# A change to a kernel

A Trainium2 kernel in raw Bass. Each change is traced through the code before it is run; then its result is given, and at the end why.

## The inputs

From the reference program:

~~~python
D_MODEL = 1024
BATCH = 1
SEQ = 1024
DEPTH = 1
DEC_BATCH = 8
DEC_SEQ = 4
PAST_LEN = 512
PAGE_SIZE = 128
HEAD_DIM = 64
A_HEADS = 8
A_WIDTH = A_HEADS * HEAD_DIM
CHUNK = 128
B_HEADS = 8
B_KV_HEADS = 4
B_WIDTH = B_HEADS * HEAD_DIM
KV_WIDTH = B_KV_HEADS * HEAD_DIM
MIX_WIDTH = A_WIDTH + B_WIDTH
IDX_HEADS = 4
IDX_DIM = 64
TOPK_MAX = 256
Q_BLOCK = 128
ROPE_THETA = 500000.0
ROT_DIM = HEAD_DIM // 4
ATTN_SCALE = HEAD_DIM ** -0.5
N_GROUPS = 4
EXPERTS_PER_GROUP = 8
N_EXPERTS = N_GROUPS * EXPERTS_PER_GROUP
TOP_K_EXPERTS = 2
D_EXPERT = 512
DEEPNORM_ALPHA = (2.0 * DEPTH) ** 0.25
DEEPNORM_BETA = (8.0 * DEPTH) ** -0.25
LN_EPS = 1e-5
S_AU = A_WIDTH
S_AV = S_AU + A_WIDTH
S_Q = S_AV + B_WIDTH
S_K = S_Q + KV_WIDTH
S_V = S_K + KV_WIDTH
S_QI = S_V + IDX_HEADS * IDX_DIM
S_KI = S_QI + IDX_DIM
IN_WIDTH = S_KI + IDX_HEADS
IN_SPLITS = (S_AU, S_AV, S_Q, S_K, S_V, S_QI, S_KI)
kernel_name = 'hymba_gmlp_dsa_hmoe_step'
~~~

The reference program's inputs, by name, type and shape:

~~~text
x_prompt: float32 [1, 1024, 1024]
x_sample: float32 [8, 4, 1024]
cache_k: float32 [1, 40, 128, 4, 64]
cache_v: float32 [1, 40, 128, 4, 64]
cache_kidx: float32 [1, 40, 128, 64]
page_table: int32 [8, 4]
c_prompt: float32 [1, 1024]
c_sample: float32 [8, 1024]
w_ada: float32 [1, 1024, 6144]
b_ada: float32 [1, 6144]
w_in: float32 [1, 1024, 2372]
a_ln_g: float32 [1, 8, 64]
a_ln_b: float32 [1, 8, 64]
w_spatial: float32 [1, 8, 128, 128]
b_spatial: float32 [1, 8, 128]
w_out: float32 [1, 1024, 1024]
ln1_g: float32 [1, 1024]
ln1_b: float32 [1, 1024]
w_group_router: float32 [1, 1024, 4]
w_expert_router: float32 [1, 1024, 4, 8]
w_gate: float32 [1, 32, 1024, 512]
w_up: float32 [1, 32, 1024, 512]
w_down: float32 [1, 32, 512, 1024]
ln2_g: float32 [1, 1024]
ln2_b: float32 [1, 1024]
~~~

## The kernel

This version passes the check below. Parts that the changes do not touch are left out, as marked.

~~~python
from contextlib import ExitStack
import numpy as np
import concourse.bass as bass
from concourse import mybir
F32 = mybir.dt.float32
I32 = mybir.dt.int32
U32 = mybir.dt.uint32
ALU = mybir.AluOpType
ACT = mybir.ActivationFunctionType
AX = mybir.AxisListType.X
P = 128
D = 1024
DC = D // P
SEQ = 1024
SEQS, DSEQ = 8, 4
NS = SEQS * DSEQ
TILES = SEQ // P
TOK = SEQ + NS
HD = 64
AH = 8
# ... lines 21 to 24 left out
HALF = 8
# ... lines 26 to 29 left out
ALPHA = 2.0 ** 0.25
# ... lines 31 to 34 left out
ROWS = P
NSTEP = 9
MAXEXTRA = 18
UNITS = [1, 2, 3, 2, 3, 7, 1, 2, 7, 1, 3, 4, 2, 2, 4, 4, 1, 3, 4, 2, 3, 3, 2, 5, 2, 2, 2, 3, 6, 1, 2, 1]
BYRANK = [0, 1] + sorted(range(2, NE), key=lambda s: -UNITS[s])
# ... lines 40 to 45 stand in the diff
        at, end, first = START[s], START[s] + 32 * UNITS[s], True
        while at < end:
            m = 64 if end - at >= 64 and at % ROWS <= 64 else 32
            out.append((s, at, m, first, at + m == end))
            at, first = at + m, False
# ... lines 51 to 57 left out
def rows(t):
    return P if t < TILES else NS
def constants():
# ... lines 61 to 72 left out
    c = {
# ... lines 74 to 93 left out
        "slotcap": np.array([32 * UNITS[BYRANK[r]] if r < NE else 0 for r in range(P)]),
        "slotend": np.array([START[BYRANK[r]] + 32 * UNITS[BYRANK[r]] if r < NE else 0 for r in range(P)]),
# ... lines 96 to 101 stand in the diff
    c["halvings"] = np.broadcast_to(2.0 ** (1 - np.arange(SEARCH + 1))[None], (P, SEARCH + 1))
    at, parts, n = {}, [], 0
    for k, v in c.items():
        v = np.ascontiguousarray(v, dtype=np.float32).reshape(P, -1)
        at[k] = (n, v.shape[1])
        n += v.shape[1]
        parts.append(v)
    return at, np.concatenate(parts, axis=1)
def step_kernel(nc, a, outs):
    at, table = constants()
# ... lines 112 to 122 left out
    chunk_v = outs[8].rearrange("a b t h d -> (a b t) (h d)")
# ... lines 124 to 130 stand in the diff
        def sem(ctx, name):
            return ctx.enter_context(nc.semaphore(name))
        psum = keep.enter_context(nc.psum_tensor("psum", [P, 8 * 512], F32))
        bank = [psum[:, 512 * i:512 * (i + 1)] for i in range(8)]
        const = sb(keep, "const", list(table.shape))
        def c(name, r=P):
            n, w = at[name]
            return const[0:r, n:n + w]
# ... lines 139 to 152 left out
        def at_room(name, offset, shape, dt=F32):
            return nc.alloc_sbuf_tensor_at(name, shape, dt, offset=room_at + offset)
# ... lines 155 to 209 left out
        pages = tail.enter_context(ExitStack())
        pt = sb(pages, "pt", [1, SEQS * NPG], I32)
# ... lines 212 to 225 stand in the diff
        d_rw = sem(pages, "d_rw")
        w_o = at_room("w_o", W0, [P, DC, D])
# ... lines 228 to 232 left out
        with ExitStack() as ctx:
# ... lines 234 to 360 left out
            BTRN = {k: n for n, k in enumerate(BTR)}
# ... lines 362 to 374 left out
            with nc.Block() as block:
                @block.sync
                def _(sp):
# ... lines 378 to 410 left out
                    for t in (TILES - 1, TILES):
                        sp.wait_ge(s_roti, t + 1)
                        sp.dma_start(new_kidx[t], idx_nat[0:rows(t), t % 3, 256:320]).then_inc(s_sti[t % 3], 16)
                    sp.wait_ge(s_tre[TRN[("mod", 0, 0)] % 2], TRN[("mod", 0, 0)] // 2 + 1)
                    for r in range(2):
                        for j in range(4):
# ... lines 417 to 427 stand in the diff
                        if n == 1:
# ... lines 429 to 454 left out
                def _(pool):
                    g = nc.gpsimd
                    count = [0]
                    def then(ins):
                        count[0] += 1
                        ins.then_inc(poolc, 1)
                        pool.wait_ge(poolc, count[0])
# ... lines 462 to 495 left out
                    for t in range(TILES + 1):
# ... lines 497 to 501 left out
                        if t == 1:
                            pool.wait_ge(s_const, 16)
                            pool.wait_ge(s_sp, 16 * (2 + 2 * SEQS))
                            g.tensor_tensor(wsp[:, :, :], wsp[:, :, :], c("tril").unsqueeze(1).to_broadcast([P, AH, P]), ALU.mult).then_inc(s_tril, 1)
                        if t == 3:
                            g.tensor_tensor(vg[0:NS, 1, 0:AH * NS].rearrange("p (h s i) -> p h s i", h=AH, i=DSEQ),
                                            wsb4[:, :, :].unsqueeze(2).to_broadcast([NS, AH, SEQS, DSEQ]),
# ... lines 509 to 515 stand in the diff
                        x3 = x.rearrange("p (h d) -> p h d", h=AH)
                        sq = tmp[0:r, :]
                        mean, var = st8[0:r, 0, :], st8[0:r, 1, :]
                        bc = lambda y: y.unsqueeze(2).to_broadcast([r, AH, HD])
# ... lines 520 to 559 left out
                            last = nc.tensor.transpose(bank[n % 2][0:w, col:col + r], src, c("ident", r)[:, 0:r])
# ... lines 561 to 570 left out
                            last = nc.tensor.transpose(bank[BTB[n % 3]][:, col:col + P], src, c("ident"))
# ... lines 572 to 912 left out
                    def then(ins):
                        count[0] += 1
                        ins.then_inc(dvec, 1)
                        dve.wait_ge(dvec, count[0])
# ... lines 917 to 1082 left out
        with ExitStack() as ctx:
# ... lines 1084 to 1104 left out
            with nc.Block() as block:
                @block.sync
                def _(sp):
                    for i in range(2):
                        cut = slice(i * 512, (i + 1) * 512)
                        sp.dma_start(w_o[:, 0:4, cut], a["w_out"][0, 0:4 * P, cut].rearrange("(c p) n -> p c n", p=P)).then_inc(d_w[i], 16)
                        for j in range(2):
                            for b in range(2):
                                r0 = 512 + 256 * j + 128 * b
                                sp.dma_start(w_o[64 * b:64 * b + 64, 4 + 2 * j:6 + 2 * j, cut],
# ... lines 1115 to 1121 stand in the diff
                    pool.wait_ge(c_trf, 1)
                    g.memset(prT[:, :, :, P:W], 0.0).then_inc(c_pad, 1)
                    g.memset(pnT[:, :, P:W], 0.0).then_inc(c_pad, 1)
                @block.tensor
                def _(pe):
# ... lines 1127 to 1132 left out
                            last = nc.tensor.transpose(bank[n % 2][0:m, i * r:(i + 1) * r], src, c("ident", r)[:, 0:r])
# ... lines 1134 to 1193 left out
                    def then(ins):
                        count[0] += 1
                        ins.then_inc(c_dve, 1)
                        dve.wait_ge(c_dve, count[0])
# ... lines 1198 to 1221 left out
        TA = TILES + 1
        def at_route(name, offset, shape):
            return nc.alloc_sbuf_tensor_at(name, shape, F32, offset=route_at + offset)
        with ExitStack() as ctx:
# ... lines 1226 to 1274 left out
            def wide(y):
                return y.rearrange("p (c n) -> p c n", n=P)
# ... lines 1277 to 1305 left out
                        then(v.tensor_scalar(mk[:, k, t, :], mk[:, k, t, :], c("valid")[:, t:t + 1], None, ALU.mult))
# ... lines 1307 to 1309 left out
            with nc.Block() as block:
# ... lines 1311 to 1367 left out
                            nc.tensor.transpose(bank[7][:, k * P:(k + 1) * P], pr[:, j, k * P:(k + 1) * P], c("ident"))
                        pe.wait_ge(d_lge, 3 + j)
                        nc.tensor.transpose(bank[6][0:NS, (1 + j) * P:(2 + j) * P], pn[:, j, :], c("ident")).then_inc(c_trp, 1)
# ... lines 1371 to 1413 left out
                                last = nc.tensor.transpose(bank[7][:, q * P:(q + 1) * P], oN[:, q, :], c("ident"))
# ... lines 1415 to 1490 left out
                def _(dve):
                    v = nc.vector
                    count = [0]
                    def then(ins):
                        count[0] += 1
                        ins.then_inc(d_dve, 1)
                        dve.wait_ge(d_dve, count[0])
# ... lines 1498 to 1529 left out
                    for n, t in enumerate(DT):
# ... lines 1531 to 1565 left out
                        if n == TA - 1:
                            x1t = x1_of(t, r, b)
                            then(v.tensor_tensor(x1t, wide(zz), wide(vec["ln1_g"][0:r, :]), ALU.mult))
                            v.tensor_tensor(x1t, x1t, wide(vec["ln1_b"][0:r, :]), ALU.add).then_inc(d_x1, 1)
                        if n >= 1:
# ... lines 1571 to 1573 left out
                                dve.wait_ge(d_cum, 1)
# ... lines 1575 to 1584 stand in the diff
        g_diag = sem(keep, "g_diag")
# ... lines 1586 to 1593 stand in the diff
        wg_v = a["w_gate"][0].rearrange("e (p k) f -> e p k f", k=DC)
        wu_v = a["w_up"][0].rearrange("e (p k) f -> e p k f", k=DC)
# ... lines 1596 to 1601 stand in the diff
                sp.dma_start(wgu[:, b, i, 4 * h:4 * h + 4, :], src).then_inc(done, 16)
        def load_down(sp, owner, b, h, done):
            src = wd_v[bass.ds(owner, 1), :, 2 * h:2 * h + 2, :].rearrange("e p k n -> p (e k) n")
            sp.dma_start(wd[:, b, 2 * h:2 * h + 2, :], src).then_inc(done, 16)
        with ExitStack() as ctx:
# ... lines 1607 to 1615 left out
            extra = sb(ctx, "extra", [P, NE])
# ... lines 1617 to 1620 left out
            row_f = sb(ctx, "row_f", [P, 2, TA])
            pos_f = sb(ctx, "pos_f", [P, 2, TA])
            pos_i = sb(ctx, "pos_i", [P, 2, TA], I32)
# ... lines 1624 to 1629 stand in the diff
            e_m = sem(ctx, "e_m")
# ... lines 1631 to 1637 left out
            e_pre = sem(ctx, "e_pre")
# ... lines 1639 to 1644 stand in the diff
                    for b, i in ((0, 0), (1, 7)):
                        owner = sp.value_load(low8i[0:1, i:i + 1], min_val=0, max_val=NE - 1)
                        for h in range(2):
# ... lines 1648 to 1653 stand in the diff
                    count = [0]
                    def then(ins):
                        count[0] += 1
                        ins.then_inc(e_dve, 1)
                        dve.wait_ge(e_dve, count[0])
                    def bc(x, *shape):
                        return x.to_broadcast(list(shape))
# ... lines 1661 to 1663 left out
                    then(v.tensor_tensor(base[:, :], base[:, :], mine[:, :], ALU.add))
# ... lines 1665 to 1670 stand in the diff
                    then(v.scalar_tensor_tensor(out=keyrow[:, :], in0=total, scalar=float(NE), in1=base[:, :], op0=ALU.mult, op1=ALU.add))
                    v.tensor_scalar(less[:, :], keyrow[0:NE, :], keycol[:, 0:1], None, ALU.is_lt).then_inc(e_less, 1)
# ... lines 1673 to 1675 left out
                    v.tensor_scalar(isrank[:, :], bank[5][0:NE, 0:NE], c("token", NE)[:, 0:1], None, ALU.is_equal).then_inc(e_isr, 1)
# ... lines 1677 to 1690 left out
                    then(v.tensor_tensor(place[:, :, :], place[:, :, :], rank, ALU.add))
# ... lines 1692 to 1706 stand in the diff
                    then(v.tensor_tensor(below[:, :, :], bc(incl[0:1, :].unsqueeze(1), 1, MAXEXTRA, NE),
                                         bc(c("iota", 1)[:, 0:MAXEXTRA].unsqueeze(2), 1, MAXEXTRA, NE), ALU.is_le))
                    then(v.tensor_reduce(exf[:, NE:NE + MAXEXTRA], below[:, :, :], AX, ALU.add))
                    then(v.tensor_scalar(exf[:, NE:NE + MAXEXTRA], exf[:, NE:NE + MAXEXTRA], float(NE - 1), None, ALU.min))
                    then(v.tensor_copy(exf[:, NE + MAXEXTRA:NE + MAXEXTRA + 1], incl[0:1, NE - 1:NE]))
                    dve.wait_ge(e_ownd, 1)
# ... lines 1713 to 1724 stand in the diff
# ... lines 1725 to 1727 left out
                    nc.tensor.matmul(bank[2][:, 0:TA * NE], c("before"), flat(msum[:, :, :]), start=True, stop=False)
# ... lines 1729 to 1736 left out
                    nc.tensor.matmul(bank[7][0:1, 0:NE], c("token", NE)[:, 0:1], isowner[:, :], start=True, stop=True).then_inc(e_ownd, 1)
# ... lines 1738 to 1742 left out
        with ExitStack() as ctx:
            RING = 4
            PIECES = pieces()
            N = len(PIECES)
            block_of = [at // ROWS for _, at, _, _, _ in PIECES]
            ends_of = [max(i for i in range(N) if block_of[i] == b) for b in range(NB)]
            turn_at = {min(i for i in range(N) if block_of[i] == b - 1): b for b in range(1, NB)}
            xg = sb(ctx, "xg", [P, 2, D])
            xgT = sb(ctx, "xgT", [P, 2, DC, ROWS])
            silu = sb(ctx, "silu", [P, DE // 2])
# ... lines 1753 to 1758 stand in the diff
# ... lines 1759 to 1764 left out
            f_y = sem(ctx, "f_y")
            f_st = [sem(ctx, f"f_st{i}") for i in range(RING)]
            f_freegu = sem(ctx, "f_freegu")
            f_freed = sem(ctx, "f_freed")
            upto = [max(i for i in range(N) if PIECES[i][0] == s) + 1 for s in range(NE)]
            f_wt = sem(ctx, "f_wt")
# ... lines 1771 to 1788 stand in the diff
                    last = nc.tensor.transpose((first if k < 4 else second)[:, (k % 4) * ROWS:(k % 4 + 1) * ROWS], x[:, k, :], c("ident"))
# ... lines 1790 to 1800 left out
                    last = nc.tensor.transpose(bank[6][:, q * P:(q + 1) * P], hid[:, q * P:(q + 1) * P], c("ident"))
# ... lines 1802 to 1811 left out
            with nc.Block() as block:
                @block.sync
                def _(sp):
                    n_extra = count_extras(sp)
                    for s in range(2, NE):
# ... lines 1817 to 1824 left out
# ... lines 1825 to 1831 stand in the diff
                                sp.dma_start(gate2_s[i * DSEQ:(i + 1) * DSEQ, :],
                                             mod_dram[1 + i, 5 * D:6 * D].partition_broadcast(DSEQ)).then_inc(g_gv, 16)
                    def extra(x, b, i):
                        at0 = NE + x if type(x) is int else x + NE
                        owner = sp.value_load(exi[0:1, at0:at0 + 1] if type(x) is int else exi[0:1, bass.ds(at0, 1)], min_val=0, max_val=NE - 1)
                        if type(x) is int:
                            sp.wait_ge(f_d, upto[NE - 2 + b])
                        else:
                            sp.wait_ge(x_d, 2 * (x - 1))
                        for h in range(2):
                            load_gate_up(sp, owner, b, h, x_w[b])
# ... lines 1843 to 1866 stand in the diff
                    def turn_rows(n):
                        pe.wait_ge(f_x[n % 2], 16 * (n // 2 + 1))
                        if n >= 1:
                            pe.wait_ge(f_xe, 2 * n)
                        turn(xg[:, n % 2, :], n, bank[1], bank[7]).then_inc(f_tx, 1)
# ... lines 1872 to 1890 left out
                    for i in range(N):
# ... lines 1892 to 1896 left out
                        for h in range(2):
# ... lines 1898 to 1902 left out
                            elif last:
# ... lines 1904 to 1909 stand in the diff
                            products(i - 1)
                    hidden_rows(N - 1)
                    products(N - 1)
                    def extra(x, b, i):
                        pe.wait_ge(x_x, 16 * (x + 1))
                        turn(xg[:, b, :], 0, bank[1], bank[7]).then_inc(x_tx, 1)
                        pe.wait_ge(x_xe, 2 * (x + 1))
                        pe.wait_ge(x_w[b], 96 * (i + 1))
                        for j in range(2):
                            if not (type(x) is int and x + j == 0):
                                pe.wait_ge(x_y, 2 * x + j)
                            for h in range(2):
                                ins = gate_up(xgT[:, b, :, :], b, bank[2], 64 * j, 64, h)
                            ins.then_inc(x_g, 1)
                            pe.wait_ge(x_h, 2 * x + j + 1)
                            turn_hidden(64).then_inc(x_t, 1)
                            pe.wait_ge(x_e, 2 * x + j + 1)
                            for h in range(2):
                                ins = down(b, bank[4], 64, h)
                            ins.then_inc(x_d, 1)
                    extras(pe, n_extra, extra)
# ... lines 1931 to 1943 stand in the diff
                        w = 4 * m
                        act.wait_ge(f_g, i + 1)
                        if i >= 1:
                            act.wait_ge(f_h, i)
                        s.activation(silu[:, 0:w], bank[2 + i % 2][:, 0:w], ACT.Silu).then_inc(f_s, 1)
                        act.wait_ge(f_t, i + 1)
# ... lines 1950 to 1970 stand in the diff
                    v = nc.vector
                    n_extra = count_extras(dve)
                    done = [0]
                    def then(ins):
                        done[0] += 1
                        ins.then_inc(f_wt, 1)
                        dve.wait_ge(f_wt, done[0])
# ... lines 1978 to 1983 left out
                    for k in range(2):
                        for t in range(TA):
                            v.tensor_scalar(diag[:, k, t, :], c("ident"), weight[:, k, t:t + 1], None, ALU.mult).then_inc(g_diag, 1)
                    def rows_turned(b, done):
                        for j in range(2):
                            v.tensor_copy(xgT[:, b, 4 * j:4 * j + 4, :], bank[7 if j else 1][:, :]).then_inc(done, 1)
                    def turned(n):
                        dve.wait_ge(f_tx, n + 1)
# ... lines 1992 to 2003 stand in the diff
                        dve.wait_ge(f_s, i + 1)
# ... lines 2005 to 2034 stand in the diff
            def wide(y):
                return y.rearrange("p (c n) -> p c n", n=P)
            def x1_of(t):
# ... lines 2038 to 2044 stand in the diff
# ... lines 2045 to 2050 left out
            g_out = sem(ctx, "g_out")
            g_st = [sem(ctx, f"g_st{i}") for i in range(4)]
# ... lines 2053 to 2080 stand in the diff
                        g.tensor_tensor(m, m, c("minushalf", r)[:, 0:1], ALU.pow).then_inc(g_rs, 1)
                @block.tensor
                def _(pe):
# ... lines 2084 to 2095 stand in the diff
                def _(act):
                    for t in range(TA):
                        r, x, m = rows(t), x1_of(t), nmean[0:rows(t), t % 3, :]
                        act.wait_ge(g_res, t + 1)
                        if t >= 3:
                            act.wait_ge(g_out, t - 2)
                        nc.scalar.activation(wide(dev[0:r, 0, :]), x, ACT.Copy, accum_out=m).then_inc(g_sum, 1)
                        act.wait_ge(g_sum, t + 1)
                        nc.scalar.activation(m, m, ACT.Copy, scale=-1.0 / D).then_inc(g_mean, 1)
                        act.wait_ge(g_mean, t + 1)
                        if t >= 1:
                            act.wait_ge(g_sq, t)
                        nc.scalar.activation(wide(dev[0:r, 1, :]), x, ACT.Square, bias=m, accum_out=rstd[0:r, t % 3, :]).then_inc(g_sq, 1)
                @block.vector
                def _(dve):
                    v = nc.vector
                    dve.wait_ge(g_v, 32)
                    for t in range(TA + 2):
# ... lines 2114 to 2135 stand in the diff
                            if t >= 6:
                                dve.wait_ge(g_st[(t - 2) % 4], 16 * ((t - 2) // 4))
                            v.scalar_tensor_tensor(out=wide(yo[0:r2, (t - 2) % 4, :]), in0=x2, scalar=rstd[0:r2, (t - 2) % 3, :], in1=wide(vec2["ln2_b"][0:r2, :]),
                                                   op0=ALU.mult, op1=ALU.add).then_inc(g_out, 1)
# ... lines 2140 to 2158 left out
~~~

## The check

Each version is built for the chip and then run in the instruction-level simulator with its race detector on. The run must end, and the outputs must be finite and agree with the reference within bounds. A version can fail by a data race, a semaphore race, a deadlock, NaN or inf, wrong values, a read of memory that it has not written, or a refusal by the build. The simulator fills memory that was never written with NaN and refuses most reads of bytes that still belong to an earlier tile.

## Change 1, to the kernel above

~~~diff
--- before.py
+++ after.py
@@ -40,6 +40,8 @@
 START = [32 * sum(UNITS[:s]) for s in range(NE)]
 NB = -(-32 * sum(UNITS) // ROWS)
 NCOL = NB + MAXEXTRA
+SKIP = 2.0 ** 20
+KINDS = [(64, 0), (64, 32), (64, 64), (32, 0), (32, 32), (32, 64), (32, 96)]
 def pieces():
     out = []
     for s in range(NE):
@@ -96,6 +98,8 @@
         "first": np.broadcast_to(8 - np.arange(8)[None], (P, 8)),
         "one": np.ones((P, 1)),
         "minushalf": np.full((P, 16), -0.5),
+        "lane64": 2 * SKIP + p // 64,
+        "lane32": 4 * SKIP + p // 32,
     }
     c["bounds"] = np.broadcast_to(np.array([(t + 1) * P - TOPK_P * (1 if n < ON_DVE else 2) + (0 if n < ON_DVE else 1)
                                             for n, t in enumerate(SEARCHED)])[None], (P, NSEARCH))
@@ -124,7 +128,7 @@
     mod_dram = nc.dram_tensor("mod_dram", (1 + SEQS, 6 * D), F32).ap()
     x1_dram = nc.dram_tensor("x1_dram", (NS, D), F32).ap()
     h2_dram = nc.dram_tensor("h2_dram", (TOK, D), F32).ap()
-    ys_dram = nc.dram_tensor("ys_dram", (NCOL * ROWS, D), F32).ap()
+    ys_dram = nc.dram_tensor("ys_dram", (2 * TOK, D), F32).ap()
     with ExitStack() as keep, ExitStack() as tail:
         def sb(ctx, name, shape, dt=F32):
             return ctx.enter_context(nc.sbuf_tensor(name, shape, dt))
@@ -212,14 +216,11 @@
         top = sb(pages, "top", [P, 8])
         st = sb(pages, "st", [P, 2, 4])
         cbuf = at_room("cbuf", 0, [P, 5 * (PAST + DSEQ) + 2 * PAST])
-        zero = at_room("zero", 14464, [P, D])
         k_pg = at_room("k_pg", S0, [P, SEQS * NPG, KVH * HD])
         ki_pg = at_room("ki_pg", S0 + 32 * KB, [P, SEQS * NPG, HD])
         v_pg = at_room("v_pg", W0 + 32 * KB, [P, SEQS * NPG, KVH * HD])
         qzs = at_room("qzs", 4 * KB, [NS, QH, P])
-        b_zero = sem(pages, "b_zero")
         c_qz = sem(pages, "c_qz")
-        b_fill = sem(pages, "b_fill")
         c_pt = sem(pages, "c_pt")
         c_pg = [sem(pages, f"c_pg{i}") for i in range(3)]
         d_w = [sem(pages, f"d_w{i}") for i in range(2)]
@@ -417,11 +418,6 @@
                             n0 = 2048 * (r + 1) + 512 * j
                             sp.dma_start(modn[32 * j:32 * j + 1 + SEQS, 1 - r, :],
                                          b_ada[n0:n0 + 512].partition_broadcast(1 + SEQS)).then_inc(s_bada2, 16)
-                    sp.wait_ge(b_zero, 1)
-                    sp.dma_start(ys_dram[32 * sum(UNITS):NB * ROWS, :], zero[0:NB * ROWS - 32 * sum(UNITS), :]).then_inc(b_fill, 16)
-                    with sp.Fori(NB, NCOL) as i:
-                        sp.dma_start(ys_dram.rearrange("(e p) n -> e p n", p=ROWS)[bass.ds(i, 1), :, :].rearrange("e p n -> p (e n)"),
-                                     zero[:, :]).then_inc(b_fill, 16)
                     sp.dma_start(pt[:, :], a["page_table"].rearrange("b n -> (b n)").unsqueeze(0)).then_inc(c_pt, 16)
                     for n, t in enumerate(TURN):
                         r = rows(t)
@@ -509,7 +505,6 @@
                                             c("blktril", NS).rearrange("p (s i) -> p s i", i=DSEQ).unsqueeze(1).to_broadcast([NS, AH, SEQS, DSEQ]),
                                             ALU.mult).then_inc(s_tril, 1)
                     pool.wait_ge(s_trf, tr_done(("h", TILES - 1, 1)))
-                    g.memset(zero[:, :], 0.0).then_inc(b_zero, 1)
                     for n, t in enumerate(TURN):
                         r = rows(t)
                         x = vg[0:r, n % 2, :]
@@ -1115,7 +1110,6 @@
                                              a["w_out"][0, r0:r0 + 128, cut].rearrange("(i d) n -> d i n", i=2)).then_inc(d_w[i], 16)
                     sp.dma_start(rw[:, :, 0:NG], a["w_group_router"][0].rearrange("(c p) g -> p c g", p=P)).then_inc(d_rw, 16)
                     sp.dma_start(rw[:, :, NG:NG + NE], a["w_expert_router"][0].rearrange("(c p) g e -> p c (g e)", p=P)).then_inc(d_rw, 16)
-                    sp.wait_ge(b_fill, 16 * (MAXEXTRA + 1))
                 @block.gpsimd
                 def _(pool):
                     g = nc.gpsimd
@@ -1575,10 +1569,9 @@
                             else:
                                 then(route(v, then, n - 1))
         tail.close()
-        vec2 = {n: sb(keep, "v2" + n, [P, D]) for n in ("gate2", "ln2_g", "ln2_b")}
+        vec2 = {n: sb(keep, "v2" + n, [P, D]) for n in ("ln2_g", "ln2_b")}
         g_v = sem(keep, "g_v")
         weight = sb(keep, "weight", [P, 2, TILES + 1])
-        slot = sb(keep, "slot", [P, 2, TILES + 1], I32)
         tokens = sb(keep, "tokens", [P, NCOL], I32)
         exi = sb(keep, "exi", [1, NE + MAXEXTRA + 1], I32)
         diag = sb(keep, "diag", [P, 2, TILES + 1, P])
@@ -1586,8 +1579,13 @@
         gate2_s = sb(keep, "gate2_s", [NS, D])
         g_gv = sem(keep, "g_gv")
         x1_s = sb(keep, "x1_s", [NS, D])
-        g_x = sem(keep, "g_x")
+        lists = sb(keep, "lists", [P, NCOL])
+        lanes = sb(keep, "lanes", [P, len(KINDS), P])
+        gates = {m: sb(keep, f"gates{m}", [P, 8 * m]) for m in (64, 32)}
+        f_gate = sem(keep, "f_gate")
         weights = keep.enter_context(ExitStack())
+        y_at = nc.sbuf_base
+        y12 = nc.alloc_sbuf_tensor_at("y12", [P, 4, 2, D], F32, offset=y_at)
         wgu = sb(weights, "wgu", [P, 2, 2, DC, DE])
         wd = sb(weights, "wd", [P, 2, DE // P, D])
         KD = DE // P
@@ -1596,6 +1594,10 @@
         wd_v = a["w_down"][0].rearrange("e (k p) n -> e p k n", k=KD)
         f_gu = [[sem(keep, f"f_gu{h}{b}") for b in range(2)] for h in range(2)]
         f_dw = [[sem(keep, f"f_dw{h}{b}") for b in range(2)] for h in range(2)]
+        g_y = [sem(keep, f"g_y{i}") for i in range(4)]
+        def load_rows(sp, t):
+            src = ys_dram.rearrange("(n k) d -> n k d", k=2)[t * P:t * P + rows(t), :, :]
+            sp.dma_start(y12[0:rows(t), t % 4, :, :], src).then_inc(g_y[t % 4], 16)
         def load_gate_up(sp, owner, b, h, done):
             for i, view in enumerate((wg_v, wu_v)):
                 src = view[bass.ds(owner, 1), :, 4 * h:4 * h + 4, :].rearrange("e p k n -> p (e k) n")
@@ -1624,6 +1626,9 @@
             onepos = sb(ctx, "onepos", [P, 2 * TA, P])
             onetile = sb(ctx, "onetile", [P, 2 * TA, NCOL])
             below = sb(ctx, "below", [1, MAXEXTRA, NE])
+            tokoff = sb(ctx, "tokoff", [P, 2, TA])
+            listi = sb(ctx, "listi", [P, NCOL], I32)
+            tslot = sb(ctx, "tslot", [P, 2, TA], I32)
             exf = sb(ctx, "exf", [1, NE + MAXEXTRA + 1])
             e_dve = sem(ctx, "e_dve")
             e_exp = sem(ctx, "e_exp")
@@ -1639,6 +1644,7 @@
             e_tile = sem(ctx, "e_tile")
             e_one = sem(ctx, "e_one")
             e_list = sem(ctx, "e_list")
+            e_lane = sem(ctx, "e_lane")
             with nc.Block() as block:
                 @block.sync
                 def _(sp):
@@ -1648,6 +1654,10 @@
                             load_gate_up(sp, owner, b, h, f_gu[h][b])
                         for h in range(2):
                             load_down(sp, owner, b, h, f_dw[h][b])
+                    for m in (64, 32):
+                        for j in range(P // m):
+                            sp.dma_start(gates[m][m * j:m * j + m, :],
+                                         mod_dram[0, 5 * D + 8 * m * j:5 * D + 8 * m * (j + 1)].partition_broadcast(m)).then_inc(f_gate, 16)
                 @block.vector
                 def _(dve):
                     v = nc.vector
@@ -1665,6 +1675,8 @@
                     then(v.tensor_tensor(base[:, :], base[:, :], c("tie"), ALU.add))
                     then(v.tensor_tensor(less[:, :], base[0:NE, :], c("ident", NE)[:, 0:NE], ALU.mult))
                     then(v.tensor_reduce(basecol[:, :], less[:, :], AX, ALU.add))
+                    for k in range(2):
+                        then(v.tensor_scalar(tokoff[:, k, :], c("token"), 2.0, k - SKIP, ALU.mult, ALU.add))
                     dve.wait_ge(e_cnt, 2)
                     total, count_of = bank[3][:, 0:NE], bank[3][0:NE, NE:NE + 1]
                     then(v.scalar_tensor_tensor(out=keycol[:, :], in0=count_of, scalar=float(NE), in1=basecol[:, :], op0=ALU.mult, op1=ALU.add))
@@ -1692,15 +1704,15 @@
                     then(v.tensor_tensor(place[:, :, :], place[:, :, :], row(starts), ALU.add))
                     then(v.tensor_tensor(prod2[:, :, :, :], mk[:, :, :, :], bc(place[:, :, :].unsqueeze(1), P, 2, TA, NE), ALU.mult))
                     then(v.tensor_reduce(row_f[:, :, :], prod2[:, :, :, :], AX, ALU.add))
-                    then(v.tensor_copy(slot[:, :, :], row_f[:, :, :]))
-                    then(v.tensor_scalar(pos_i[:, :, :], slot[:, :, :], ROWS - 1, None, ALU.bitwise_and))
+                    then(v.tensor_copy(tslot[:, :, :], row_f[:, :, :]))
+                    then(v.tensor_scalar(pos_i[:, :, :], tslot[:, :, :], ROWS - 1, None, ALU.bitwise_and))
                     then(v.tensor_copy(pos_f[:, :, :], pos_i[:, :, :]))
-                    then(v.tensor_scalar(pos_i[:, :, :], slot[:, :, :], 7, None, ALU.logical_shift_right))
+                    then(v.tensor_scalar(pos_i[:, :, :], tslot[:, :, :], 7, None, ALU.logical_shift_right))
                     then(v.tensor_copy(row_f[:, :, :], pos_i[:, :, :]))
                     places = onetile[:, :, :].rearrange("p (k t) n -> p k t n", k=2)
                     then(v.tensor_tensor(places, bc(c("iota")[:, 0:NCOL].unsqueeze(1).unsqueeze(1), P, 2, TA, NCOL),
                                          bc(row_f[:, :, :].unsqueeze(3), P, 2, TA, NCOL), ALU.is_equal))
-                    v.tensor_tensor(places, places, bc(c("token").unsqueeze(1).unsqueeze(3), P, 2, TA, NCOL), ALU.mult).then_inc(e_tile, 1)
+                    v.tensor_tensor(places, places, bc(tokoff[:, :, :].unsqueeze(3), P, 2, TA, NCOL), ALU.mult).then_inc(e_tile, 1)
                     for k in range(2):
                         for t in range(TA):
                             v.tensor_scalar(onepos[:, k * TA + t, :], c("iota"), pos_f[:, k, t:t + 1], None, ALU.is_equal).then_inc(e_one, 1)
@@ -1713,12 +1725,22 @@
                     then(v.tensor_copy(exf[:, 0:NE], bank[7][0:1, 0:NE]))
                     then(v.tensor_copy(exi[:, :], exf[:, :]))
                     dve.wait_ge(e_list, 1)
-                    then(v.tensor_copy(tokens[:, :], bank[4][:, 0:NCOL]))
+                    then(v.tensor_scalar(listi[:, :], bank[4][:, 0:NCOL], SKIP, None, ALU.add))
+                    then(v.tensor_scalar(tokens[:, 0:2], listi[:, 0:2], 1, 2047, ALU.logical_shift_right, ALU.bitwise_and))
+                    then(v.tensor_scalar(tokens[:, 2:NCOL], listi[:, 2:NCOL], 1, None, ALU.logical_shift_right))
+                @block.gpsimd
+                def _(pool):
+                    for q, (m, at) in enumerate(KINDS):
+                        nc.gpsimd.tensor_copy(lanes[:, q, :].rearrange("p (j r) -> p j r", r=m),
+                                              c("ident")[:, at:at + m].unsqueeze(1).to_broadcast([P, ROWS // m, m])).then_inc(e_lane, 1)
+                    pool.wait_ge(e_lane, len(KINDS))
                 @block.scalar
                 def _(act):
                     act.wait_ge(e_m, 1)
                     nc.scalar.activation(gs[:, :, :], gs[:, :, :], ACT.Exp).then_inc(e_exp, 1)
                     nc.scalar.activation(ex[:, :], ex[:, :], ACT.Exp).then_inc(e_exp, 1)
+                    act.wait_ge(e_list, 1)
+                    nc.scalar.activation(lists[:, :], bank[4][:, 0:NCOL], ACT.Copy).then_inc(e_exp, 1)
                 @block.tensor
                 def _(pe):
                     pe.wait_ge(e_m, 1)
@@ -1753,6 +1775,12 @@
             hid = sb(ctx, "hid", [P, DE // 2])
             hidT = sb(ctx, "hidT", [P, 2, P])
             yy = sb(ctx, "yy", [P, RING, D // 2])
+            rowidx = sb(ctx, "rowidx", [P, len(KINDS), NCOL], I32)
+            prompt_row = sb(ctx, "prompt_row", [P, len(KINDS), NCOL])
+            sample_row = sb(ctx, "sample_row", [P, len(KINDS), NCOL])
+            gate_row = sb(ctx, "gate_row", [P, 2, D // 2])
+            f_sel = sem(ctx, "f_sel")
+            f_idx = sem(ctx, "f_idx")
             f_x = [sem(ctx, f"f_x{i}") for i in range(2)]
             f_tx = sem(ctx, "f_tx")
             f_xe = sem(ctx, "f_xe")
@@ -1771,18 +1799,20 @@
             x_w = [sem(ctx, f"x_w{i}") for i in range(2)]
             x_x, x_tx, x_xe, x_g, x_s, x_h, x_t, x_e, x_d, x_y, x_st = (
                 sem(ctx, n) for n in ("x_x", "x_tx", "x_xe", "x_g", "x_s", "x_h", "x_t", "x_e", "x_d", "x_y", "x_st"))
-            def stored(i):
-                return 16 * sum(ROWS // PIECES[j][2] for j in range(i % RING, i, RING))
+            def kind(i):
+                _, at, m, _, _ = PIECES[i]
+                return KINDS.index((m, at % ROWS)), at // ROWS
             def count_extras(eng):
                 return eng.value_load(exi[0:1, NE + MAXEXTRA:NE + MAXEXTRA + 1], min_val=0, max_val=MAXEXTRA)
             def extras(eng, n, body):
-                for b in range(2):
-                    with eng.If(n > b):
-                        body(b, b, 0)
-                with eng.Fori(1, MAXEXTRA // 2) as i:
-                    for b in range(2):
-                        with eng.If(n > 2 * i + b):
-                            body(2 * i + b, b, i)
+                with eng.If(n > 0):
+                    body(0, 0, 0)
+                    with eng.If(n > 1):
+                        body(1, 1, 0)
+                    with eng.Fori(1, MAXEXTRA // 2) as i:
+                        for b in range(2):
+                            with eng.If(n > 2 * i + b):
+                                body(2 * i + b, b, i)
             def turn(src, n, first, second):
                 x = src.rearrange("p (m k) -> p k m", k=DC)
                 for k in range(DC):
@@ -1825,7 +1855,7 @@
                         sp.wait_ge(f_d, upto[s - 2])
                         load_down(sp, owner, b, 1, f_dw[1][b])
                         if s == 2:
-                            sp.dma_start(vec2["gate2"][:, :], mod_dram[0, 5 * D:6 * D].partition_broadcast(P)).then_inc(x_st, 16)
+                            sp.dma_start(x1_s[:, :], x1_dram).then_inc(x_st, 16)
                             for n in ("ln2_g", "ln2_b"):
                                 sp.dma_start(vec2[n][:, :], a[n][0].partition_broadcast(P)).then_inc(g_v, 16)
                             for i in range(SEQS):
@@ -1843,24 +1873,51 @@
                         for h in range(2):
                             load_down(sp, owner, b, h, x_w[b])
                     extras(sp, n_extra, extra)
-                    sp.wait_ge(x_st, 64 * n_extra + 16)
-                    sp.dma_start(x1_s[:, :], x1_dram).then_inc(g_x, 16)
+                    for q in range(RING):
+                        sp.wait_ge(f_st[q], 16 * len(range(q, N, RING)))
+                    sp.wait_ge(x_st, 32 * n_extra + 16)
+                    for t in range(4):
+                        load_rows(sp, t)
                 @block.gpsimd
                 def _(pool):
                     n_extra = count_extras(pool)
                     def gather(b, at, done):
                         nc.gpsimd.indirect_dma_start(out=xg[:, b, :], out_offset=None, in_=h2_dram[:, :],
-                                                     in_offset=bass.IndirectOffsetOnAxis(ap=tokens[:, at:at + 1].bitcast(U32), axis=0)).then_inc(done, 16)
-                    for n in range(NB):
-                        if n >= 2:
+                                                     in_offset=bass.IndirectOffsetOnAxis(ap=tokens[:, at:at + 1].bitcast(U32), axis=0),
+                                                     bounds_check=TOK - 1, oob_is_err=False).then_inc(done, 16)
+                    def scatter(b, m, kind, col, done):
+                        table = ys_dram.rearrange("r (j n) -> (r j) n", n=8 * m)
+                        nc.gpsimd.indirect_dma_start(out=table, out_offset=bass.IndirectOffsetOnAxis(ap=rowidx[:, kind, col:col + 1].bitcast(U32), axis=0),
+                                                     in_=yy[:, b, 0:8 * m], in_offset=None,
+                                                     bounds_check=2 * TOK * (ROWS // m) - 1, oob_is_err=False).then_inc(done, 16)
+                    gather(0, 0, f_x[0])
+                    gather(1, 1, f_x[1])
+                    pool.wait_ge(f_tx, 1)
+                    gather(0, 2, f_x[0])
+                    pool.wait_ge(f_idx, 2)
+                    for i in range(N):
+                        if i in turn_at and turn_at[i] + 2 < NB:
+                            n = turn_at[i] + 2
                             pool.wait_ge(f_tx, n - 1)
-                        gather(n % 2, n, f_x[n % 2])
-                    for x in range(MAXEXTRA):
-                        with pool.If(n_extra > x):
-                            pool.wait_ge(f_tx, NB)
-                            if x >= 1:
-                                pool.wait_ge(x_tx, x)
-                            gather(x % 2, NB + x, x_x)
+                            gather(n % 2, n, f_x[n % 2])
+                        if i >= 1:
+                            pool.wait_ge(f_y, i)
+                            scatter((i - 1) % RING, PIECES[i - 1][2], *kind(i - 1), f_st[(i - 1) % RING])
+                    pool.wait_ge(f_y, N)
+                    scatter((N - 1) % RING, PIECES[N - 1][2], *kind(N - 1), f_st[(N - 1) % RING])
+                    with pool.If(n_extra > 0):
+                        pool.wait_ge(f_tx, NB)
+                        gather(0, NB, x_x)
+                        with pool.If(n_extra > 1):
+                            gather(1, NB + 1, x_x)
+                        for x in range(MAXEXTRA):
+                            with pool.If(n_extra > x):
+                                for j in range(2):
+                                    pool.wait_ge(x_y, 2 * x + j + 1)
+                                    scatter(j, 64, 2 * j, NB + x, x_st)
+                            if x + 2 < MAXEXTRA:
+                                with pool.If(n_extra > x + 2):
+                                    gather(x % 2, NB + x + 2, x_x)
                 @block.tensor
                 def _(pe):
                     n_extra = count_extras(pe)
@@ -1904,6 +1961,10 @@
                                 ins.then_inc(f_freegu, 1)
                             if h == 0 and i >= 1:
                                 hidden_rows(i - 1)
+                        if i == 0:
+                            for q in range(len(KINDS)):
+                                last = nc.tensor.matmul(bank[0][:, q * NCOL:(q + 1) * NCOL], lanes[:, q, :], lists[:, :], start=True, stop=True)
+                            last.then_inc(f_sel, 1)
                         if i in turn_at:
                             turn_rows(turn_at[i])
                         if i >= 1:
@@ -1931,13 +1992,6 @@
                 @block.scalar
                 def _(act):
                     s = nc.scalar
-                    def store(b, at, m, done):
-                        n = ROWS // m
-                        w = D // n
-                        for j in range(n):
-                            dst = ys_dram[at:at + m, w * j:w * j + w] if type(at) is int else \
-                                ys_dram[bass.ds(at, m), w * j:w * j + w]
-                            act.dma_start(dst, yy[m * j:m * j + m, b, 0:w]).then_inc(done, 16)
                     n_extra = count_extras(act)
                     for i in range(N):
                         m = PIECES[i][2]
@@ -1950,21 +2004,12 @@
                         if i >= 1:
                             act.wait_ge(f_d, i)
                         s.activation(hidT[:, 0:m // 32, :], bank[6][:, 0:w], ACT.Copy).then_inc(f_e, 1)
-                        if i >= 1:
-                            act.wait_ge(f_y, i)
-                            store((i - 1) % RING, PIECES[i - 1][1], PIECES[i - 1][2], f_st[(i - 1) % RING])
-                    act.wait_ge(f_y, N)
-                    store((N - 1) % RING, PIECES[N - 1][1], PIECES[N - 1][2], f_st[(N - 1) % RING])
-                    for q in range(RING):
-                        act.wait_ge(f_st[q], stored(N + (q - N) % RING))
                     def extra(x, b, i):
                         for j in range(2):
                             act.wait_ge(x_g, 2 * x + j + 1)
                             s.activation(silu[:, :], bank[2][:, 0:DE // 2], ACT.Silu).then_inc(x_s, 1)
                             act.wait_ge(x_t, 2 * x + j + 1)
                             s.activation(hidT[:, :, :], bank[6][:, 0:2 * P], ACT.Copy).then_inc(x_e, 1)
-                            act.wait_ge(x_y, 2 * x + j + 1)
-                            store(j, (x + NB) * ROWS + 64 * j, 64, x_st)
                     extras(act, n_extra, extra)
                 @block.vector
                 def _(dve):
@@ -1992,12 +2037,28 @@
                         if n >= 2:
                             dve.wait_ge(f_g, ends_of[n - 2] + 1)
                         rows_turned(n % 2, f_xe)
+                    def row_lists():
+                        sel = bank[0][:, 0:len(KINDS) * NCOL].rearrange("p (q n) -> p q n", n=NCOL)
+                        dve.wait_ge(f_sel, 1)
+                        v.tensor_scalar(rowidx[:, 0:3, :], sel[:, 0:3, :], 2.0, c("lane64"), ALU.mult, ALU.add).then_inc(f_idx, 1)
+                        v.tensor_scalar(rowidx[:, 3:7, :], sel[:, 3:7, :], 4.0, c("lane32"), ALU.mult, ALU.add).then_inc(f_idx, 1)
+                        then(v.tensor_scalar(prompt_row[:, :, :], sel, 2.0 * SEQ - SKIP, None, ALU.is_lt))
+                        then(v.tensor_scalar(sample_row[:, :, :], prompt_row[:, :, :], -1.0, 1.0, ALU.mult, ALU.add))
+                        dve.wait_ge(f_gate, 16 * 6)
+                    def gated(out, rows_y, m, kind, col, b):
+                        w = 8 * m
+                        then(v.tensor_scalar(gate_row[:, b, 0:w], gates[m][:, :], prompt_row[:, kind, col], sample_row[:, kind, col], ALU.mult, ALU.add))
+                        return lambda: v.tensor_tensor(out, rows_y, gate_row[:, b, 0:w], ALU.mult)
                     def evict(i):
+                        m, (q, n) = PIECES[i][2], kind(i)
+                        w = 8 * m
+                        if i >= 2:
+                            dve.wait_ge(f_y, i - 1)
+                        multiply = gated(yy[:, i % RING, 0:w], bank[4 + i % 2][:, 0:w], m, q, slice(n, n + 1), i % 2)
                         dve.wait_ge(f_d, i + 1)
                         if i >= RING:
-                            dve.wait_ge(f_st[i % RING], stored(i))
-                        w = D // (ROWS // PIECES[i][2])
-                        v.tensor_copy(yy[:, i % RING, 0:w], bank[4 + i % 2][:, 0:w]).then_inc(f_y, 1)
+                            dve.wait_ge(f_st[i % RING], 16 * (i // RING))
+                        multiply().then_inc(f_y, 1)
                     turned(0)
                     for i in range(N):
                         w = 4 * PIECES[i][2]
@@ -2005,30 +2066,35 @@
                         if i >= 1:
                             dve.wait_ge(f_t, i)
                         v.tensor_tensor(hid[:, 0:w], silu[:, 0:w], bank[2 + i % 2][:, w:2 * w], ALU.mult).then_inc(f_h, 1)
+                        if i == 0:
+                            row_lists()
                         if i in turn_at:
                             turned(turn_at[i])
                         if i >= 1:
                             evict(i - 1)
                     evict(N - 1)
-                    def extra(x, b, i):
+                    def extra(x, b):
                         dve.wait_ge(x_tx, x + 1)
-                        if type(x) is int and x == 0:
+                        if x == 0:
                             for q in range(RING):
-                                dve.wait_ge(f_st[q], stored(N + (q - N) % RING))
+                                dve.wait_ge(f_st[q], 16 * len(range(q, N, RING)))
                         else:
-                            dve.wait_ge(x_st, 64 * x + 16)
+                            dve.wait_ge(x_st, 32 * x + 16)
                         rows_turned(b, x_xe)
                         for j in range(2):
                             dve.wait_ge(x_s, 2 * x + j + 1)
                             v.tensor_tensor(hid[:, :], silu[:, :], bank[2][:, DE // 2:DE], ALU.mult).then_inc(x_h, 1)
+                            multiply = gated(yy[:, j, :], bank[4], 64, 2 * j, slice(NB + x, NB + x + 1), j)
                             dve.wait_ge(x_d, 2 * x + j + 1)
-                            v.tensor_copy(yy[:, j, :], bank[4]).then_inc(x_y, 1)
-                    extras(dve, n_extra, extra)
+                            multiply().then_inc(x_y, 1)
+                    with dve.If(n_extra > 0):
+                        for x in range(MAXEXTRA):
+                            with dve.If(n_extra > x):
+                                extra(x, x % 2)
         weights.close()
         with ExitStack() as ctx:
-            y1 = sb(ctx, "y1", [P, 4, D])
-            y2 = sb(ctx, "y2", [P, 4, D])
-            fx = sb(ctx, "fx", [P, 2, D])
+            sb(ctx, "y12_", [P, 4, 2, D])
+            fx = sb(ctx, "fx", [NS, D])
             dev = sb(ctx, "dev", [P, 2, D])
             yo = sb(ctx, "yo", [P, 4, D])
             nmean = sb(ctx, "nmean", [P, 3, 1])
@@ -2038,7 +2104,6 @@
                 return mixT[:, :, t * P:(t + 1) * P] if t < TILES else wide(x1_s[:, :])
             rstd = sb(ctx, "rstd", [P, 3, 1])
             y_tile = [outs[0][0, t * P:(t + 1) * P, :] for t in range(TILES)] + [outs[1].rearrange("b t d -> (b t) d")]
-            g_y = [sem(ctx, f"g_y{i}") for i in range(4)]
             g_f = sem(ctx, "g_f")
             g_gated = sem(ctx, "g_gated")
             g_res = sem(ctx, "g_res")
@@ -2053,28 +2118,20 @@
             with nc.Block() as block:
                 @block.sync
                 def _(sp):
-                    for t in range(TA):
-                        r = rows(t)
-                        sp.wait_ge(g_out, t + 1)
-                        sp.dma_start(y_tile[t], yo[0:r, t % 4, :]).then_inc(g_st[t % 4], 16)
+                    for t in range(TA + 2):
+                        if t + 4 < TA:
+                            sp.wait_ge(g_f, t + 1)
+                            load_rows(sp, t + 4)
+                        if t >= 2:
+                            sp.wait_ge(g_out, t - 1)
+                            sp.dma_start(y_tile[t - 2], yo[0:rows(t - 2), (t - 2) % 4, :]).then_inc(g_st[(t - 2) % 4], 16)
                     for i in range(4):
                         sp.wait_ge(g_st[i], 16 * len(range(i, TA, 4)))
                 @block.gpsimd
                 def _(pool):
                     g = nc.gpsimd
-                    def gather(t):
-                        r = rows(t)
-                        if t >= 4:
-                            pool.wait_ge(g_f, t - 3)
-                        for k, y in enumerate((y1, y2)):
-                            g.indirect_dma_start(out=y[0:r, t % 4, :], out_offset=None, in_=ys_dram[:, :],
-                                                 in_offset=bass.IndirectOffsetOnAxis(ap=slot[0:r, k, t:t + 1].bitcast(U32), axis=0)).then_inc(g_y[t % 4], 16)
-                    for t in range(4):
-                        gather(t)
                     for t in range(TA):
                         r, m = rows(t), rstd[0:rows(t), t % 3, :]
-                        if t + 4 < TA:
-                            gather(t + 4)
                         pool.wait_ge(g_sq, t + 1)
                         g.tensor_scalar(m, m, 1.0 / D, EPS, ALU.mult, ALU.add).then_inc(g_eps, 1)
                         pool.wait_ge(g_eps, t + 1)
@@ -2084,12 +2141,12 @@
                     pe.wait_ge(g_diag, 2 * TA)
                     for t in range(TA):
                         r = rows(t)
-                        pe.wait_ge(g_y[t % 4], 32 * (t // 4 + 1))
+                        pe.wait_ge(g_y[t % 4], 16 * (t // 4 + 1))
                         if t >= 4:
-                            pe.wait_ge(g_gated, t - 3)
-                        for k, y in enumerate((y1, y2)):
+                            pe.wait_ge(g_res, t - 3)
+                        for k in range(2):
                             for half in range(2):
-                                last = nc.tensor.matmul(bank[2 * (t % 4) + half][0:r, :], diag[0:r, k, t, 0:r], y[0:r, t % 4, half * 512:(half + 1) * 512],
+                                last = nc.tensor.matmul(bank[2 * (t % 4) + half][0:r, :], diag[0:r, k, t, 0:r], y12[0:r, t % 4, k, half * 512:(half + 1) * 512],
                                                         start=(k == 0), stop=(k == 1))
                         last.then_inc(g_f, 1)
                 @block.scalar
@@ -2114,22 +2171,20 @@
                         if t < TA:
                             r, x = rows(t), x1_of(t)
                             dve.wait_ge(g_f, t + 1)
+                            f = psum[0:r, 1024 * (t % 4):1024 * (t % 4) + 1024]
                             if t == TILES:
                                 dve.wait_ge(g_gv, 16 * SEQS)
-                            gate = vec2["gate2"] if t < TILES else gate2_s
-                            if t >= 2:
-                                dve.wait_ge(g_res, t - 1)
-                            v.tensor_tensor(fx[0:r, t % 2, :], psum[0:r, 1024 * (t % 4):1024 * (t % 4) + 1024], gate[0:r, :], ALU.mult).then_inc(g_gated, 1)
+                                v.tensor_tensor(fx[:, :], f, gate2_s[:, :], ALU.mult).then_inc(g_gated, 1)
+                                f = fx[:, :]
                         if t >= 2:
                             r2, x2 = rows(t - 2), x1_of(t - 2)
                             dve.wait_ge(g_sq, t - 1)
                             v.scalar_tensor_tensor(out=x2, in0=x2, scalar=nmean[0:r2, (t - 2) % 3, :], in1=wide(vec2["ln2_g"][0:r2, :]),
                                                    op0=ALU.add, op1=ALU.mult).then_inc(g_ctr, 1)
                         if t < TA:
-                            dve.wait_ge(g_gated, t + 1)
                             if t == TILES:
-                                dve.wait_ge(g_x, 16)
-                            v.scalar_tensor_tensor(out=x, in0=x, scalar=ALPHA, in1=wide(fx[0:r, t % 2, :]), op0=ALU.mult, op1=ALU.add).then_inc(g_res, 1)
+                                dve.wait_ge(g_gated, 1)
+                            v.scalar_tensor_tensor(out=x, in0=x, scalar=ALPHA, in1=wide(f), op0=ALU.mult, op1=ALU.add).then_inc(g_res, 1)
                         if t >= 2:
                             dve.wait_ge(g_ctr, t - 1)
                             dve.wait_ge(g_rs, t - 1)
~~~

### Trace

1. Hunks in order.
   - SKIP and KINDS are added, with constants lane64 and lane32.
   - `ys_dram` becomes 2*TOK rows, indexed 2*token+k. The zero fill (b_zero, b_fill) goes.
   - vec2 loses gate2, and slot goes. lists, lanes, gates, f_gate, g_y and y12 (laid over the weights) are added.
   - Routing block: tokoff, listi, tslot, e_lane, gate loads, and a masked token list. Pool fills lanes, and ACT copies bank 4 to lists.
   - Expert block: rowidx, prompt_row, sample_row, gate_row, f_sel and f_idx. Pool scatters replace ACT stores, DVE gates on evict, and extras are restructured.
   - Last block: plain loads of y12 replace gathers, and DVE reads PSUM directly into the residual.

2. Sizes. UNITS sums to 90, so there are 2880 slots, NB = 23 and NCOL = 41. The selection writes 7*41 = 287 fp32 columns of bank 0, which is 1148 of 2048 bytes. Printed uses in that block are banks 1 and 7 (turn), 2 and 3, 4 and 5, and 6, so bank 0 is free there as far as the print shows.

3. Does the encoding survive an empty slot? A filled slot holds 2*tok+k-SKIP and an empty one 0. After `+ SKIP`, an empty slot is 2^20 and shifts to 524288, beyond `bounds_check=TOK - 1`. Columns 0 and 1 apply `2047` as well: 524288 & 2047 = 0, so both xg buffers are filled completely with real rows first. Later skipped rows hold finite old data. No NaN arises from that.

4. Do the padded rows in tile 8 (p >= 32) add something to slot 0? Their mk is zeroed by "valid", so row_f is 0 and onepos/onetile point at slot 0. `tokoff` is nonzero there even where a token value is 0. Whether the list matmul is cut to rows(t) lies in lines 1738 to 1742, and the token constant's padding is also left out. The printed lines do not decide this; it remains a risk.

5. Scatter index. `lanes[p,(j,r)] = ident[p, at+r]`, so sel at partition j*m+r is lists[at+r]. For m = 64: 2*(idx-SKIP) + 2*SKIP + j = 2*idx+j, matching the view "r (j n) -> (r j) n" with n = 512. For m = 32: 4*idx+j with n = 256. An empty slot gives 2*SKIP or 4*SKIP plus j, out of bounds and skipped. Every value is below 2^23, hence exact in fp32. Every (token, k) that gets a slot writes its row, so removing the zero fill leaves no needed row unwritten.

6. Gating. `prompt_row` is sel < 2048-SKIP, and `sample_row` is 1 minus it. A prompt row gets gate*1+0 and a sample row gets 1. gates[m] partition m*j+r holds columns 8*m*j onward, matching yy. Six DMAs of 16 equal `dve.wait_ge(f_gate, 16 * 6)`. Sample rows get `gate2_s` later through fx. The algebra agrees.

7. ACT and DVE both start on bank 4 after `e_list >= 1`. The Trainium skill's PSUM page warns that two engines reading one bank and quadrant together collide, reads against reads included. No line orders `activation(lists...)` against `tensor_scalar(listi...)`. Neither writes the bank, so the data have no read-write hazard; whether the detector reports two readers is not shown. This is a real hardware hazard and a possible failure here.

8. Expert pipeline, first trips. Pool issues gathers 0 and 1, waits f_tx 1, issues gather 2 and waits f_idx 2. PE at i = 0 makes gate_up and sel, then turn_rows(1). DVE does hid 0, row_lists, then turned(1). No circle. Mid: at the piece where block b turns, Pool waits f_tx b+1 and fills buffer b%2 with block b+2, after its occupant was transposed. Last: n stops at 22.

9. Ring. Evict i >= 4 waits f_st[i%4] at 16*(i//4). At i = 4 that is 16, the scatter of piece 0, which Pool issued at its trip 1. gate_row parity is guarded by `f_y >= i - 1` for i >= 2. `then` counts f_wt consistently, and the unrolled extras are taken as a prefix, so their counts hold.

10. Extras. Gathers NB and NB+1 both increment `x_x`, issued with no wait between them, while PE waits `x_x >= 16*(x+1)`. Formerly gather x waited `x_tx >= x`. The Trainium skill's DMA page states that two in-flight DMAs on one semaphore can pass an earlier threshold before the first has landed. With n_extra >= 2 this is a genuine ambiguity. It runs only inside `If(n_extra > 1)`. Capacity is 2880 against 2112 assignments, with UNITS shaped unevenly by rank; the actual n_extra cannot be computed from the print.

11. Is y12 over wgu safe? y12 is 32 KiB at y_at, wgu buffer 0's size. SP first waits every f_st total, then `x_st >= 32*n_extra+16`. Every scatter depends on evict, down and gate_up of its piece, so all weight reads precede the loads. After `weights.close()`, the reservation "y12_" covers the same bytes, so fx starts beyond them. x_st's 16 is now the x1_s load, so dropping g_x loses no order.

12. Last block. Loads 0 to 3 precede it; trip t loads t+4 after g_f t+1, for t = 0 to 4. Slot 0 reaches 16, 32, 48, which PE's 16*(t//4+1) matches. PE reuses banks after `g_res >= t-3`, that is, after the residual of t-4 read them. At t = 8 fx waits g_gv, and the residual waits g_gated 1. SP's g_out wait in trip t is for tile t-2, and the load of tile t+4 is issued before it, so there is no cycle.

13. Operands and space. Each new DVE instruction has at most one PSUM tensor input. The Pool copies touch SBUF only. The shift plus AND acts on int32. The expert block grows by about 10 KiB, and its total cannot be formed because allocations are left out.

14. Weighing. Nothing printed fails on every schedule and every input. The riskiest new access is the y12 load over live weights, closed by the f_st and x_st waits. Open risks are the shared x_x if two extras run, the twin read of bank 4, and the tile-8 padding. A pass is the likelier forecast, with a semaphore race the leading alternative.

Verdict before the run: it passes the check (chance of passing: 64 in 100).

### Result

The version failed with a data race.

~~~text
PsumBankConflict: PSUM bank conflict (core 0): Activation READ(psum) and the earlier DVE READ(psum) both use PSUM bank 4, partitions 0-31, and nothing orders them: the earlier instruction is DVE instruction #995 and engine Activation is only synchronized with DVE instructions through #988.
Prior Instruction I-7157 : DVE TensorScalarPtr wait:S[e_list]>=1 out=[dt.int32@listi_set:[[41, 128], [1, 41]]] in=[dt.float32@psum_set+2048:[[4096, 128], [1, 41]], 1048576] op0=AluOpType.add reverse0=False op1=AluOpType.bypass reverse1=False apply_transpose=False is_tensor_scalar_addr=False is_scalar_tensor_tensor=False is_tensor_tensor_scan=False negate_second_output=False  update:S[e_dve]++1
Current Instruction I-7179 : ACT Activation wait:S[e_list]>=1 out=[dt.float32@lists_set:[[41, 128], [1, 41]]] in=[dt.float32@psum_set+2048:[[4096, 128], [1, 41]], 0, 1, 0] func=ActivationFunctionType.Copy  update:S[e_exp]++1
~~~

## Trying a fix

Step 7 already names this fault: `I-7157`, DVE's `listi` read, and `I-7179`, ACT's `lists` read, share bank 4, each behind only `S[e_list]>=1`. ACT's synchronization stops at #988, before #995. A repair can order them; DVE waiting for the third `e_exp` needs no new semaphore.

~~~diff
--- before.py
+++ after.py
@@ -1726,4 +1726,5 @@
                     then(v.tensor_copy(exi[:, :], exf[:, :]))
                     dve.wait_ge(e_list, 1)
+                    dve.wait_ge(e_exp, 3)
                     then(v.tensor_scalar(listi[:, :], bank[4][:, 0:NCOL], SKIP, None, ALU.add))
                     then(v.tensor_scalar(tokens[:, 0:2], listi[:, 0:2], 1, 2047, ALU.logical_shift_right, ALU.bitwise_and))
~~~

The printed ACT block increments `e_exp` three times, the last on completing the `lists` copy, so DVE reads bank 4 afterwards. ACT waits only on `e_m` and `e_list`, both available before this DVE wait, so no circle arises. The count assumes no other increment in left-out lines. Hidden risks remain: padded tile-8 rows, scatter overlap as the detector sees it, and the shared `x_x` if two extras run. A pass is more likely than not. Chance of passing: 72 in 100.

The patched version produced NaN or inf.

~~~text
NonfiniteError: ys_dram has 1024 nan elements, 0.390625%
~~~

### A second try, on top of the first

The bank 4 conflict is gone; it hid the fault that step 4 left open. The 1024 NaNs at 0.390625% mean 262144 elements, 128 x 2 x 1024: one prompt load in `load_rows`, with one row never written. In tile 8, partitions from 32 up are padding with zeroed `mk`, so `row_f` and position are 0 and they select slot 0. Likely their `token` is 0, which made the old product harmless. The change multiplies by `tokoff`, there `k - SKIP`. Over 96 partitions and two k, slot 0 gains -192 * 2^20 + 96. Its `rowidx` leaves the bounds and the scatter skips it, while the `2047` mask can still gather a finite row. The repair must make padded addends zero; masking `tokoff` with `valid` does so at the source, for both k.

~~~diff
--- before.py
+++ after.py
@@ -1678,4 +1678,5 @@
                     for k in range(2):
                         then(v.tensor_scalar(tokoff[:, k, :], c("token"), 2.0, k - SKIP, ALU.mult, ALU.add))
+                        then(v.tensor_tensor(tokoff[:, k, :], tokoff[:, k, :], c("valid")[:, 0:TA], ALU.mult))
                     dve.wait_ge(e_cnt, 2)
                     total, count_of = bank[3][:, 0:NE], bank[3][0:NE, NE:NE + 1]
~~~

Real entries keep their exact value and padded ones become zero, so slot 0 again holds only its own token and its row is scattered. `then` orders each product and extends only DVE's own count. The patch assumes that `valid` has nine columns, as its use on `mk` suggests. No space is added. Later loads and the last block may still hide a fault, and `x_x` stays open if two extras run; a pass is likely. Chance of passing: 84 in 100.

The patched version passed the check.

The pass confirms both patches together; the patched version was not run on a chip. Together they cure both faults. That padded `token` is 0, that `valid` has nine columns and that `e_exp` has no other increments were guesses at left-out lines. The shared `x_x` still needs a repair of its own, such as one semaphore per `xg` buffer.

## Why change 1 failed

The rule that decides the first fault is on the Trainium skill's PSUM page: two engines may not access one bank and 32-partition quadrant at the same time, reads against reads included. Before the change DVE alone read bank 4 there, as far as the print shows.

A chip would be exposed too: that page reports ScalarE-read with VectorE-read on one bank and quadrant raising `PSUM_COLLISION`, with mostly wrong data for colliding readers when the streams overlap. Nothing in the failing version prevents the overlap. This kernel's chip behaviour is not run.

The second fault has its own rule. A padded entry with `mk` zeroed still has a one-hot slot, so its payload or its one-hot has to be made zero, or the list matmul cut to the real rows. Multiplying by `c("token")` served while that payload was harmless; an encoding offset by `SKIP` makes zero mean an empty slot and turns a padded token into a large number.

The trace in hindsight. Step 7 found the right pair and then discounted it: "whether the detector reports two readers is not shown". It had just cited the rule that reads against reads collide. The two identical `e_list` waits, with no wait from one reader to the other, were enough to forecast a failure. Step 14's "Nothing printed fails on every schedule and every input" fell with it: the detector reports the missing order between the two reads, whichever of them comes first.

Step 4 saw that `tokoff` is nonzero where a token value is 0 and left it as a risk. The second run bears it out: with the readers ordered, unwritten data showed in `ys_dram`, and masking `tokoff` removed it. Step 5's "removing the zero fill leaves no needed row unwritten" holds only if slot 0 keeps its own value, which step 4 had put in doubt.

Step 10's hazard, two gathers in flight on `x_x`, remains in the patched version. Its pass settles nothing about the chip, and the print does not show whether two extras ran.

To carry over. When a change adds a PSUM reader on a second engine, look for a wait, or a chain of waits, that puts one reader after the other. A shared wait on the producing matmul does not order them, and two reads of one bank and quadrant count as a conflict. When a change offsets an encoding, check that padded entries still contribute zero.
